# A change to a kernel

A Trainium2 kernel in raw Bass. Each change is traced through the code before it is run; then its result is given, and at the end why.

## The inputs

From the reference program:

~~~python
D_MODEL = 1024
BATCH = 1
SEQ = 256
DEPTH = 2
GRID_W = 64
EPS = 1e-6
MLA_HEADS = 8
MLA_Q_LORA = 256
MLA_KV_LORA = 128
MLA_NOPE = 64
MLA_ROPE = 32
MLA_V = 64
MLA_QK = MLA_NOPE + MLA_ROPE
ROPE_THETA = 10000.0
Q_BLOCK = 128
NA_HEADS = 8
NA_HD = 64
NA_KH = 8
NA_KW = 16
IN_COLS = MLA_Q_LORA + MLA_KV_LORA + MLA_ROPE + 3 * NA_HEADS * NA_HD
MIX_WIDTH = MLA_HEADS * MLA_V + NA_HEADS * NA_HD
CONV_W = 31
N_EXPERTS = 64
TOP_K = 8
N_GROUPS = 8
TOPK_GROUPS = 4
D_EXPERT = 256
D_SHARED = 256
ROUTED_SCALE = 2.5
MOE_BLOCK = 256
kernel_name = "hybrid_mla_natten_conformer_moe_encoder"
_drawn_inputs = setup_inputs
def setup_inputs(seed: int = 0) -> dict:
    key = jax.random.key(seed)
    ks = iter(jax.random.split(key, 48))
    D = D_MODEL
    n_att = (DEPTH + 1) // 2
    n_conv = DEPTH // 2
    def nrm(shape, scale):
        return jax.random.normal(next(ks), shape, jnp.float32) * scale
    def gain(shape):
        return 1.0 + nrm(shape, 0.1)
    return {
        "x": nrm((BATCH, SEQ, D), 1.0),
        "c": nrm((BATCH, D), 1.0),
        "norm1_w": gain((DEPTH, D)),
        "norm2_w": gain((DEPTH, D)),
        "ada_w": nrm((DEPTH, D, 6 * D), 0.5 * D ** -0.5),
        "ada_b": nrm((DEPTH, 6 * D), 0.02),
        "w_in": nrm((n_att, D, IN_COLS), D ** -0.5),
        "q_a_norm_w": gain((n_att, MLA_Q_LORA)),
        "kv_a_norm_w": gain((n_att, MLA_KV_LORA)),
        "w_q_b": nrm((n_att, MLA_Q_LORA, MLA_HEADS * MLA_QK), MLA_Q_LORA ** -0.5),
        "w_kv_b": nrm((n_att, MLA_KV_LORA, MLA_HEADS * (MLA_NOPE + MLA_V)), MLA_KV_LORA ** -0.5),
        "mla_q_norm_w": gain((n_att, MLA_QK)),
        "mla_k_norm_w": gain((n_att, MLA_QK)),
        "na_q_norm_w": gain((n_att, NA_HD)),
        "na_k_norm_w": gain((n_att, NA_HD)),
        "na_rpb": nrm((n_att, NA_HEADS, 2 * NA_KH - 1, 2 * NA_KW - 1), 0.1),
        "w_out": nrm((n_att, MIX_WIDTH, D), MIX_WIDTH ** -0.5),
        "pw1_w": nrm((n_conv, D, 2 * D), D ** -0.5),
        "pw1_b": nrm((n_conv, 2 * D), 0.02),
        "dw_w": nrm((n_conv, CONV_W, D), CONV_W ** -0.5),
        "dw_b": nrm((n_conv, D), 0.02),
        "conv_ln_w": gain((n_conv, D)),
        "conv_ln_b": nrm((n_conv, D), 0.02),
        "pw2_w": nrm((n_conv, D, D), D ** -0.5),
        "pw2_b": nrm((n_conv, D), 0.02),
        "router_w": nrm((DEPTH, D, N_EXPERTS), D ** -0.5),
        "router_b": nrm((DEPTH, N_EXPERTS), 0.01),
        "exp_w_gate": nrm((DEPTH, N_EXPERTS, D, D_EXPERT), D ** -0.5),
        "exp_w_up": nrm((DEPTH, N_EXPERTS, D, D_EXPERT), D ** -0.5),
        "exp_w_down": nrm((DEPTH, N_EXPERTS, D_EXPERT, D), D_EXPERT ** -0.5),
        "sh_w_gate": nrm((DEPTH, D, D_SHARED), D ** -0.5),
        "sh_w_up": nrm((DEPTH, D, D_SHARED), D ** -0.5),
        "sh_w_down": nrm((DEPTH, D_SHARED, D), D_SHARED ** -0.5),
    }
def setup_inputs(seed=0):
    import zlib
    import numpy as np
    out = dict(_drawn_inputs(seed))
    spreads = {}
    factors = {'q_a_norm_w': 2.861,
     'mla_q_norm_w': 2.894,
     'mla_k_norm_w': 2.871,
     'pw1_b': 4.246,
     'dw_b': 3.382,
     'conv_ln_b': 7.346,
     'pw2_b': 3.669}
    for name, (base, spread) in spreads.items():
        noise = np.random.default_rng([zlib.crc32(name.encode()), seed]).standard_normal(out[name].shape)
        drawn = base * np.exp(spread * noise) if base else spread * noise
        out[name] = __import__('jax').numpy.asarray(drawn.astype(out[name].dtype))
    for name, factor in factors.items():
        out[name] = (out[name] * factor).astype(out[name].dtype)
    return out
~~~

## The kernel

This version passes the check below. Parts that the changes do not touch are left out, as marked.

~~~python
from contextlib import ExitStack, contextmanager
import concourse.bass as bass
from concourse import mybir
P = 128
F32 = mybir.dt.float32
F32R = mybir.dt.float32r
I32 = mybir.dt.int32
ALU = mybir.AluOpType
ACT = mybir.ActivationFunctionType
AX = mybir.AxisListType.X
D = 1024
KC = D // P
T = 256
TT = T // P
# ... lines 15 to 18 left out
IN_COLS = Q_LORA + KV_LORA + ROPE + 3 * HEADS * HDV
# ... lines 20 to 51 left out
class Chain:
    def __init__(self, eng, sem):
        self.eng, self.sem, self.n = eng, sem, 0
    def link(self, ins):
        self.n += 1
        ins.then_inc(self.sem, 1)
        self.eng.wait_ge(self.sem, self.n)
def build_encoder(nc, x, c, norm1_w, norm2_w, ada_w, ada_b, w_in, q_a_norm_w, kv_a_norm_w,
# ... lines 60 to 64 left out
    with ctx:
        def sb(name, shape, dt=F32):
            return ctx.enter_context(nc.sbuf_tensor(name, shape, dt))
        banks = [ctx.enter_context(nc.psum_tensor(f"bank{i}", [P, 512], F32)) for i in range(8)]
# ... lines 69 to 71 left out
        hT = sb("hT", [P, KC, T])
# ... lines 73 to 88 left out
        def sem(name):
            s = sem_stack[-1].enter_context(nc.semaphore(phase_tag[0] + name))
            phase_sems.append(s)
            return s
# ... lines 93 to 119 left out
        def norm_sems(tag):
            return {k: sem(f"{tag}_{k}") for k in
# ... lines 122 to 126 left out
        def norm_act(act, s, l, which):
# ... lines 128 to 130 left out
            for j in (1, 3):
                act.wait_ge(s["turned"], j + 1)
                for k in (2 * j, 2 * j + 1):
                    act.activation(hT[:, k, :], banks[j][:, (k % 2) * T:(k % 2 + 1) * T], ACT.Identity,
# ... lines 135 to 139 left out
        def norm_dve(dve, s, l, which):
# ... lines 141 to 146 left out
            for j in (0, 2):
                dve.wait_ge(s["turned"], j + 1)
                for k in (2 * j, 2 * j + 1):
                    dve.tensor_scalar(hT[:, k, :], banks[j][:, (k % 2) * T:(k % 2 + 1) * T],
# ... lines 151 to 158 left out
                if k % 2:
                    last.then_inc(s["turned"], 1)
        def wait_h(eng, s):
            eng.wait_ge(s["h_dve"], 4)
            eng.wait_ge(s["h_act"], 4)
        first_gu = [[sem(f"gate_up_in_l{l}_pair{n}") for n in range(2)] for l in range(2)]
        first_dn = [[sem(f"down_in_l{l}_pair{n}") for n in range(2)] for l in range(2)]
        def load_gate_up(sp, l, u, experts, sems):
            for b in range(2):
                dst = slot(2 * u + b)[:, 0:2 * KC * FF].rearrange("p (m k f) -> p m k f", m=2, k=KC)
                for w, src in enumerate((exp_w_gate, exp_w_up)):
                    sp.dma_start(dst[:, w], src[l, bass.ds(experts[b], 1)].rearrange("o (p k) f -> p (o k) f", k=KC)
                                 ).then_inc(sems[b], 16)
        def load_down(sp, l, u, experts, sems):
            for b in range(2):
                dst = slot(2 * u + b)[:, 2 * KC * FF:].rearrange("p (j n) -> p j n", j=2)
                sp.dma_start(dst, exp_w_down[l, bass.ds(experts[b], 1)].rearrange("o (f j) n -> f (o j) n", j=2)
                             ).then_inc(sems[b], 16)
        def load_first_pair(sp, l, n):
            load_gate_up(sp, l, n, [2 * n, 2 * n + 1], [first_gu[l][n]] * 2)
            load_down(sp, l, n, [2 * n, 2 * n + 1], [first_dn[l][n]] * 2)
        ada_in = [sem(f"ada_in{i}") for i in range(3)]
        ada_done, row_copied, row_stored = sem("ada_done"), sem("row_copied"), sem("row_stored")
        mod_in, ab_step, c_rep_ready = sem("mod_in"), sem("ab_step"), sem("c_rep_ready")
        row0 = gate_bc[:, 0:ADA_N // 4]
        c_rep0 = gate_bc[:, 512:768].rearrange("p (k m) -> p k m", k=KC)
        nw = small[:, 208:240].rearrange("p (w l k) -> p w l k", w=2, l=2)
        bcol = small[:, 240:336].rearrange("p (l j k) -> p l j k", l=2, j=6)
        mcol = small[:, 336:432].rearrange("p (l j k) -> p l j k", l=2, j=6)
        csil = small[:, 432:440]
        mod_groups = mod_dram.rearrange("l (j q n) -> (l j) q n", j=ADA_G, q=4)
        def ada_buf(n):
            return slot(2 if n >= 4 * KC else 3)[:, n % 3 * ADA_N:(n % 3 + 1) * ADA_N]
        def load_units(sp, n0, n1):
            for n in range(n0, n1):
                g, k = divmod(n, KC)
                l, j = divmod(g, ADA_G)
                if n >= 3:
                    sp.wait_ge(ada_done, n - 2)
                sp.dma_start(ada_buf(n),
                             ada_w[l].rearrange("(p k) n -> p k n", k=KC)[:, k, j * ADA_N:(j + 1) * ADA_N]
                             ).then_inc(ada_in[n % 3], 16)
        def multiply_units(pe, n0, n1, bank, c_rep):
            for n in range(n0, n1):
                g, k = divmod(n, KC)
                if k == 0 and g:
                    pe.wait_ge(row_copied, g)
                pe.wait_ge(ada_in[n % 3], 16 * (n // 3 + 1))
                for q in range(4):
                    last = pe.matmul(bank[32 * q:32 * q + 32, :], c_rep[:, k, :],
                                     ada_buf(n)[:, 512 * q:512 * q + 512], start=(k == 0), stop=(k == KC - 1))
                last.then_inc(ada_done, 1)
        def row_out(act, g, bank, row):
            act.wait_ge(ada_done, KC * (g + 1))
            if g:
                act.wait_ge(row_stored, 16 * g)
            act.copy(row, bank[:, :]).then_inc(row_copied, 1)
            act.wait_ge(row_copied, g + 1)
            act.dma_start(mod_groups[g], row[0:97:32, :]).then_inc(row_stored, 16)
        def load_mod(act, l, j0, j1, groups):
            act.wait_ge(row_stored, 16 * groups)
            with nc.allow_non_contiguous_dma("vectors by (p, k)"):
                act.dma_start(mcol[:, l, j0:j1], mod_dram[l, j0 * D:j1 * D].rearrange("(j p k) -> p j k", p=P, k=KC)
                              ).then_inc(mod_in, 16)
        def affine(dve, own, l, which):
            own.eng = dve
            j = slice(3 * which, 3 * which + 2)
            own.link(dve.tensor_tensor(mcol[:, l, j], mcol[:, l, j], bcol[:, l, j], ALU.add))
            own.link(dve.scalar_tensor_tensor(AB[:, l, which, 0], mcol[:, l, 3 * which + 1], 1.0, nw[:, which, l],
                                              ALU.add, ALU.mult))
            own.link(dve.tensor_copy(AB[:, l, which, 1], mcol[:, l, 3 * which]))
        c_in, con_in, x_in, vec_in = sem("c_in"), sem("con_in"), sem("x_in"), sem("vec_in")
        c_silu = sem("c_silu")
        toe_zeroed, toe_in, toe_stored = sem("toe_zeroed"), sem("toe_in"), sem("toe_stored")
        vecs_in = sem("vecs_in")
        win_in, wqkv_in = sem("win_in"), sem("wqkv_in")
        ccol = small[:, 8:16]
        QK_AT = TT * IN_COLS + TT * 384 + 3 * T
        toe = W[0:HEADS * RPB_H, QK_AT + GRID_W * GRID_W:QK_AT + GRID_W * GRID_W + TOE + 1]
        skew = W[0:HEADS * RPB_H, QK_AT:QK_AT + GRID_W * GRID_W].rearrange("p (c k) -> p c k", c=GRID_W)
        toe_skewed = sem("toe_skewed")
        WIN = ring[:, 0:KC * IN_COLS].rearrange("p (k n) -> p k n", k=KC)
        WQB = ring[:, KC * IN_COLS:KC * IN_COLS + 2 * 768].rearrange("p (k n) -> p k n", k=2)
        WKVB = ring[:, KC * IN_COLS + 1536:KC * IN_COLS + 1536 + D]
        own_ab = [None]
        with nc.Block() as block:
            @block.sync
            def _(sp):
                with nc.allow_non_contiguous_dma("vectors by (p, k)"):
                    sp.dma_start(ccol, pk(c[0, :])).then_inc(c_in, 16)
                load_units(sp, 0, 3)
                sp.dma_start(con[:, :], consts).then_inc(con_in, 16)
                load_units(sp, 3, KC)
                sp.dma_start(X[:, :, :], x[0].rearrange("(t p) d -> p t d", p=P)).then_inc(x_in, 16)
                wv = w_in[0].rearrange("(p k) n -> p k n", k=KC)
                for k in range(0, KC, 2):
                    if k == 2:
                        sp.wait_ge(mod_in, 16)
                    sp.dma_start(WIN[:, k:k + 2, :], wv[:, k:k + 2, :]).then_inc(win_in, 16)
            @block.gpsimd
            def _(pool):
                pool.memset(eps_half[:, :], -0.5)
                pool.memset(toe, 0.0).then_inc(toe_zeroed, 1)
                pool.wait_ge(toe_zeroed, 1)
                pool.dma_start(toe[:, GRID_W - NA_KW:GRID_W - NA_KW + RPB_W],
                               na_rpb[0].rearrange("h i j -> (h i) j")).then_inc(toe_in, 16)
                pool.wait_ge(toe_in, 16)
            @block.scalar
            def _(act):
                act.wait_ge(c_in, 16)
                act.activation(csil, ccol, ACT.Silu).then_inc(c_silu, 1)
                with nc.allow_non_contiguous_dma("vectors by (p, k)"):
                    act.dma_start(nw[:, 0], norm1_w.rearrange("l (p k) -> p l k", k=KC)).then_inc(vec_in, 16)
                    act.dma_start(nw[:, 1], norm2_w.rearrange("l (p k) -> p l k", k=KC)).then_inc(vec_in, 16)
                    for l in range(2):
                        act.dma_start(bcol[:, l], ada_b[l].rearrange("(j p k) -> p j k", p=P, k=KC)
                                      ).then_inc(vec_in, 16)
                row_out(act, 0, banks[7], row0)
                load_mod(act, 0, 0, 2, 1)
            @block.vector
            def _(dve):
                own = own_ab[0] = Chain(dve, ab_step)
                dve.wait_ge(c_silu, 1)
                dve.tensor_copy(c_rep0, csil.unsqueeze(2).broadcast_to([P, KC, 32])).then_inc(c_rep_ready, 1)
                dve.wait_ge(toe_in, 16)
                last = toe[:, GRID_W - 1:TOE]
                by_query = bass.AP(tensor=last.tensor, offset=last.offset,
                                   ap=[list(last.ap[0]), [-1, GRID_W], [1, GRID_W]])
                dve.tensor_copy(skew, by_query).then_inc(toe_skewed, 1)
                dve.wait_ge(vec_in, 64)
                dve.wait_ge(mod_in, 16)
                affine(dve, own, 0, 0)
            @block.tensor
            def _(pe):
                pe.wait_ge(c_rep_ready, 1)
                multiply_units(pe, 0, KC, banks[7], c_rep0)
        def attention():
            ns = norm_sems("attn_norm")
            wout_in = sem("wout_in")
            bias_in, bias_ready, gate_in, gate_ready = sem("bias_in"), sem("bias_ready"), sem("gate_in"), sem("gate_ready")
            proj_done, proj_dve, proj_act = sem("proj_done"), sem("proj_dve"), sem("proj_act")
            lat_sq, lat_ms, lat_rstd, lat_n, lat_T, cT_dve, cT_act = (
                sem(n) for n in ("lat_sq", "lat_ms", "lat_rstd", "lat_n", "lat_T", "cT_dve", "cT_act"))
            qkv_done, q_out, kv_out = sem("qkv_done"), sem("q_out"), sem("kv_out")
            hd_sq, hd_ms, hd_rstd, hd_ready, hdT, hdT_dve, hdT_act = (
                sem(n) for n in ("hd_sq", "hd_ms", "hd_rstd", "hd_ready", "hdT", "hdT_dve", "hdT_act"))
            s_done, nm_ready, exp_done, pT_done, pT_ready, pv_done = (
                sem(n) for n in ("s_done", "nm_ready", "exp_done", "pT_done", "pT_ready", "pv_done"))
            cat_ready, catT_done, catT_dve, catT_act, mix_done = (
                sem(n) for n in ("cat_ready", "catT_done", "catT_dve", "catT_act", "mix_done"))
            at_dve = sem("at_dve")
            wpos[0] = 0
            proj = carve(TT * IN_COLS).rearrange("p (t n) -> p t n", t=TT)
            CQN = carve(TT * 384).rearrange("p (t n) -> p t n", t=TT)
            cT = carve(3 * T).rearrange("p (c t) -> p c t", c=3)
            assert wpos[0] == QK_AT
            QK = carve(TT * 16 * QK_W).rearrange("p (t r w) -> p t r w", t=TT, r=16)
            V = carve(TT * 512).rearrange("p (t h w) -> p t h w", t=TT, h=HEADS)
            SQ = carve(16 * QK_W)
            CAT = carve(TT * D).rearrange("p (t d) -> p t d", t=TT)
            turned_at = carve(1024)
            rope_a = turned_at[:, 0:512].rearrange("p (r w) -> p r w", r=16)
            rope_b = turned_at[:, 512:1024].rearrange("p (r w) -> p r w", r=16)
            qkw = carve(2 * QK_W).rearrange("p (a w) -> p a w", a=2)
            naw = carve(2 * HDV).rearrange("p (a w) -> p a w", a=2)
            qaw = carve(Q_LORA)
            kvaw = carve(KV_LORA)
            Pr = W[:, TT * IN_COLS:TT * IN_COLS + 1536]
            assert TT * 384 + 3 * T == 1536
            prob = Pr[:, 0:1024].rearrange("p (b q k) -> p b q k", b=2, q=2)
            logit = SQ[:, 0:1024].rearrange("p (b q k) -> p b q k", b=2, q=2)
            probT = turned_at.rearrange("p (b c q) -> p b c q", b=2, c=2)
            assert KC * IN_COLS + 1536 + D <= 3 * SLOT_W
            WOUT = ring[:, 0:KC * D].rearrange("p (k n) -> p k n", k=KC)
            BIAS = ring[:, KC * D:KC * D + TT * HEADS * T].rearrange("p (t h k) -> p t h k", t=TT, h=HEADS)
# ... lines 334 to 336 left out
            catT = hT
# ... lines 338 to 346 left out
            PROJ_COLS = [(0, NA0)] + [(NA0 + 512 * i, 512) for i in range(3)]
            proj_bank = [[4, 5, 6, 0], [1, 2, 3, 4]]
# ... lines 349 to 351 left out
            UNITS_AFTER = [0, 2, 3, 3, 2, 2, 2, 2]
# ... lines 353 to 358 left out
            def square_heads(act, n):
                t, v, w, _, latent = HD[n]
                if n >= 2:
                    act.wait_ge(hd_ms, n - 1)
                if latent:
                    act.wait_ge(q_out, 3 * (t + 1))
                    act.wait_ge(kv_out, 4 * (t + 1))
                else:
                    act.wait_ge(proj_dve, 2 * (t + 1))
                    act.wait_ge(proj_act, 2 * t + 1)
                act.activation(hd_square[n % 2][:, 0:16 * w].rearrange("p (r w) -> p r w", r=16), v, ACT.Square
                               ).then_inc(hd_sq, 1)
            def head_means(dve, own, n):
                _, _, w, _, _ = HD[n]
                dve.wait_ge(hd_sq, n + 1)
                own.link(dve.tensor_reduce(hd_ss[n % 2], hd_square[n % 2][:, 0:16 * w]
                                           .rearrange("p (r w) -> p r w", r=16), AX, ALU.add))
                dve.tensor_scalar(hd_m[n % 2], hd_ss[n % 2], 1.0 / w, EPS, ALU.mult, ALU.add).then_inc(hd_ms, 1)
            def scale_heads(dve, own, n):
                t, v, w, wt, latent = HD[n]
                dve.wait_ge(hd_rstd, n + 1)
                if not latent:
                    dve.wait_ge(proj_act, 2 * t + 1)
                own.link(dve.tensor_tensor(v, v, hd_r[n % 2].unsqueeze(2).broadcast_to([P, 16, w]), ALU.mult))
                v4 = v.rearrange("p (a r) w -> p a r w", a=2)
                last = dve.tensor_tensor(v4, v4, wt.unsqueeze(2).broadcast_to([P, 2, 8, w]), ALU.mult)
                if latent:
                    own.link(last)
                    co = con[:, C_COS + t * ROPE:C_COS + (t + 1) * ROPE]
                    si = con[:, C_SIN + t * ROPE:C_SIN + (t + 1) * ROPE]
                    h2 = ROPE // 2
                    tail = v[:, :, NOPE:QK_W]
                    dve.tensor_tensor(rope_a, tail, co.unsqueeze(1).broadcast_to([P, 16, ROPE]), ALU.mult)
                    dve.tensor_tensor(rope_b[:, :, 0:h2], tail[:, :, h2:ROPE],
                                      si[:, 0:h2].unsqueeze(1).broadcast_to([P, 16, h2]), ALU.mult)
                    own.link(dve.tensor_tensor(rope_b[:, :, h2:ROPE], tail[:, :, 0:h2],
                                               si[:, h2:ROPE].unsqueeze(1).broadcast_to([P, 16, h2]), ALU.mult))
                    last = dve.tensor_tensor(tail, rope_a, rope_b, ALU.add)
                last.then_inc(hd_ready, 1)
            TURN = list(range(8, 12)) + list(range(8))
            def turned_to(i):
                g = TURN[i]
                if g < 8:
                    return QKT[:, 2 * g:2 * g + 2, :], banks[i % 6][0:QK_W, :].rearrange("p (r t) -> p r t", r=2)
                return NT[:, 2 * (g - 8):2 * (g - 8) + 2, :], banks[i % 6][:, :].rearrange("p (r t) -> p r t", r=2)
            with nc.Block() as block:
                @block.sync
                def _(sp):
                    load_units(sp, KC, 2 * KC)
                    sp.dma_start(WQB, w_q_b[0].rearrange("(k p) n -> p k n", k=2)).then_inc(wqkv_in, 16)
                    sp.dma_start(WKVB, w_kv_b[0]).then_inc(wqkv_in, 16)
                    load_units(sp, 2 * KC, MOD_END)
                    sp.wait_ge(proj_done, 8)
                    sp.wait_ge(toe_stored, 16)
                    for t in range(TT):
                        for r2 in range(2):
                            r = 2 * t + r2
                            for h in range(HEADS):
                                src = toe_v[h, NA_KH - 1 - r:NA_KH - 1 - r + ROWS].rearrange("r c k -> c r k")
                                sp.dma_start(BIAS[64 * r2:64 * r2 + 64, t, h, :].rearrange("p (r c) -> p r c", r=ROWS),
                                             src).then_inc(bias_in, 16)
                    sp.dma_start(WOUT, w_out[0].rearrange("(k p) n -> p k n", k=KC)).then_inc(wout_in, 16)
                    sp.wait_ge(bias_in, 16 * 2 * TT * HEADS)
                    sp.wait_ge(s_done, 2 * HEADS)
                    load_first_pair(sp, 0, 1)
                @block.gpsimd
                def _(pool):
                    norm_pool(pool, ns)
                    with nc.allow_non_contiguous_dma("rows for every partition"):
                        pool.dma_start(qkw[:, 0], mla_q_norm_w[0].partition_broadcast(P)).then_inc(vecs_in, 16)
                        pool.dma_start(qkw[:, 1], mla_k_norm_w[0].partition_broadcast(P)).then_inc(vecs_in, 16)
                        pool.dma_start(naw[:, 0], na_q_norm_w[0].partition_broadcast(P)).then_inc(vecs_in, 16)
                        pool.dma_start(naw[:, 1], na_k_norm_w[0].partition_broadcast(P)).then_inc(vecs_in, 16)
                        pool.dma_start(qaw, q_a_norm_w[0].partition_broadcast(P)).then_inc(vecs_in, 16)
                        pool.dma_start(kvaw, kv_a_norm_w[0].partition_broadcast(P)).then_inc(vecs_in, 16)
                    pool.wait_ge(toe_skewed, 1)
                    pool.wait_ge(win_in, 64)
                    pool.dma_start(toe_dram, skew).then_inc(toe_stored, 16)
                    for n in range(len(HD)):
                        pool.wait_ge(hd_ms, n + 1)
                        pool.tensor_tensor(hd_r[n % 2], hd_m[n % 2], eps_half[:, 0:16], ALU.pow).then_inc(hd_rstd, 1)
                        if n == 0:
                            pool.wait_ge(lat_ms, 1)
                            pool.tensor_tensor(lat_r, lat_m, eps_half[:, 0:4].rearrange("p (t a) -> p t a", t=2),
                                               ALU.pow).then_inc(lat_rstd, 1)
                    pool.wait_ge(bias_in, 16 * 2 * TT * HEADS)
                    for t in range(TT):
                        v = BIAS[:, t].rearrange("p h (r c) -> p (h r) c", r=ROWS)
                        pool.tensor_tensor(v, v, con[:, C_WIN:C_WIN + GRID_W].unsqueeze(1)
                                           .broadcast_to([P, HEADS * ROWS, GRID_W]), ALU.add).then_inc(bias_ready, 1)
                @block.scalar
                def _(act):
                    act.wait_ge(x_in, 16)
                    norm_act(act, ns, 0, 0)
                    for t in range(TT):
                        for n in (1, 3):
                            act.wait_ge(proj_done, 4 * t + n + 1)
                            c0, w = PROJ_COLS[n]
                            act.copy(proj[:, t, c0:c0 + w], banks[proj_bank[t][n]][:, 0:w]).then_inc(proj_act, 1)
                        if t == 0:
                            square_heads(act, 0)
                        row_out(act, t + 1, banks[7], row0)
                    act.wait_ge(hd_ms, 1)
                    for t in range(TT):
                        act.wait_ge(proj_dve, 2 * t + 1)
                        act.activation(SQ[:, 0:Q_LORA] if t == 0 else SQ[:, 512:512 + Q_LORA], proj[:, t, 0:Q_LORA],
                                       ACT.Square, accum_out=lat_ss[:, t, 0:1]).then_inc(lat_sq, 1)
                        act.activation(SQ[:, 256:384] if t == 0 else SQ[:, 768:896], proj[:, t, Q_LORA:Q_LORA + KV_LORA],
                                       ACT.Square, accum_out=lat_ss[:, t, 1:2]).then_inc(lat_sq, 1)
                    act.wait_ge(toe_stored, 16)
                    act.wait_ge(lat_T, 2)
                    act.copy(cT[:, 2, :], banks[6][:, 0:T]).then_inc(cT_act, 1)
                    square_heads(act, 1)
                    for t in range(TT):
                        for b in range(2):
                            act.wait_ge(qkv_done, 4 * t + 3 + b)
                            v = banks[kv_bank[t][b]][:, :].rearrange("p (h w) -> p h w", h=4)
                            act.copy(QK[:, t, 8 + 4 * b:12 + 4 * b, 0:NOPE], v[:, :, 0:NOPE]).then_inc(kv_out, 1)
                            act.copy(V[:, t, 4 * b:4 * b + 4, :], v[:, :, NOPE:NOPE + HDV]).then_inc(kv_out, 1)
                        square_heads(act, 2 + t)
                    row_out(act, 3, banks[7], row0)
                    for i in range(1, 12, 2):
                        act.wait_ge(hdT, i + 1)
                        act.copy(*turned_to(i)).then_inc(hdT_act, 1)
                    def turned(g):
                        act.wait_ge(pT_done, g + 1)
                        if g >= 2:
                            act.wait_ge(pv_done, g - 1)
                        act.copy(probT[:, g % 2], banks[2 + g % 2][:, :].rearrange("p (c q) -> p c q", c=2)
                                 ).then_inc(pT_ready, 1)
                    for g in range(16):
                        act.wait_ge(nm_ready, g + 1)
                        if g >= 2:
                            act.wait_ge(pT_done, g - 1)
                        for q in range(2):
                            src = banks[g % 2][:, q * T:(q + 1) * T] if g < 8 else logit[:, g % 2, q, :]
                            last = act.activation(prob[:, g % 2, q, :], src, ACT.Exp, bias=nmx[:, g, q:q + 1],
                                                  scale=SC_MLA if g < 8 else 1.0, accum_out=sums[:, q, g:g + 1])
                        last.then_inc(exp_done, 1)
                        if g:
                            turned(g - 1)
                    turned(15)
                    load_mod(act, 0, 3, 5, 4)
                    load_mod(act, 1, 0, 2, 4)
                    act.dma_start(gate_bc[:, :], mod_dram[0, 2 * D:3 * D].partition_broadcast(P)).then_inc(gate_in, 16)
                    act.wait_ge(pv_done, 16)
                    act.dma_start(W[:, 0:D], ada_b[0, 2 * D:3 * D].partition_broadcast(P)).then_inc(gate_in, 16)
                    for j in (1, 3):
                        act.wait_ge(catT_done, j + 1)
                        act.copy(catT[:, 2 * j:2 * j + 2, :], banks[j][:, :].rearrange("p (k t) -> p k t", k=2)
                                 ).then_inc(catT_act, 1)
                @block.vector
                def _(dve):
# ... lines 512 to 514 left out
                    for t in range(TT):
                        for n in (0, 2):
                            dve.wait_ge(proj_done, 4 * t + n + 1)
                            c0, w = PROJ_COLS[n]
                            if t == 0 and n == 0:
                                dve.wait_ge(ns["turned"], 4)
                            dve.tensor_copy(proj[:, t, c0:c0 + w], banks[proj_bank[t][n]][:, 0:w]).then_inc(proj_dve, 1)
# ... lines 522 to 527 left out
                    dve.tensor_scalar(lat_m[:, :, 1], lat_ss[:, :, 1], 1.0 / KV_LORA, EPS, ALU.mult,
                                      ALU.add).then_inc(lat_ms, 1)
                    dve.wait_ge(lat_rstd, 1)
                    for t in range(TT):
                        dve.scalar_tensor_tensor(CQN[:, t, 0:Q_LORA], proj[:, t, 0:Q_LORA], lat_r[:, t, 0:1], qaw,
                                                 ALU.mult, ALU.mult)
                        dve.scalar_tensor_tensor(CQN[:, t, Q_LORA:384], proj[:, t, Q_LORA:384], lat_r[:, t, 1:2], kvaw,
                                                 ALU.mult, ALU.mult).then_inc(lat_n, 1)
                    dve.wait_ge(toe_stored, 16)
                    dve.wait_ge(lat_T, 1)
                    dve.tensor_copy(cT[:, 0:2, :], banks[5][:, :].rearrange("p (c t) -> p c t", c=2)).then_inc(cT_dve, 1)
                    head_means(dve, own, 1)
                    scale_heads(dve, own, 1)
                    for t in range(TT):
                        qf = QK[:, t, 0:8, :].rearrange("p r w -> p (r w)")
                        for b, w in ((0, 512), (1, 256)):
                            dve.wait_ge(qkv_done, 4 * t + 1 + b)
                            dve.tensor_copy(qf[:, 512 * b:512 * b + w], banks[q_bank[t][b]][:, 0:w]).then_inc(q_out, 1)
                        dve.tensor_copy(QK[:, t, 8:16, NOPE:QK_W],
                                        proj[:, t, 384:NA0].unsqueeze(1).broadcast_to([P, 8, ROPE])).then_inc(q_out, 1)
                    dve.wait_ge(con_in, 16)
                    for t in range(TT):
                        head_means(dve, own, 2 + t)
                    for t in range(TT):
                        scale_heads(dve, own, 2 + t)
                    for i in range(0, 12, 2):
                        dve.wait_ge(hdT, i + 1)
                        dve.tensor_copy(*turned_to(i)).then_inc(hdT_dve, 1)
                    def heads_out(kind):
                        dve.wait_ge(pv_done, 8 * (kind + 1))
                        own.link(dve.reciprocal(rsum[:, :, 8 * kind:8 * kind + 8], sums[:, :, 8 * kind:8 * kind + 8]))
                        for q in range(2):
                            dve.tensor_tensor(
                                CAT[:, q, 512 * kind:512 * kind + 512].rearrange("p (h w) -> p h w", h=8),
                                banks[4 + 2 * q + kind][:, :].rearrange("p (h w) -> p h w", h=8),
                                rsum[:, q, 8 * kind:8 * kind + 8].unsqueeze(2).broadcast_to([P, 8, HDV]),
                                ALU.mult).then_inc(cat_ready, 1)
                    for g in range(16):
                        dve.wait_ge(s_done, g + 1)
                        sv = banks[g % 2][:, :].rearrange("p (q k) -> p q k", q=2)
                        if g < 8:
                            own.link(dve.tensor_reduce(mx[:, g], sv, AX, ALU.max))
                            dve.tensor_scalar(nmx[:, g], mx[:, g], -SC_MLA, None, ALU.mult).then_inc(nm_ready, 1)
                        else:
                            if g == 8:
                                dve.wait_ge(bias_ready, 2)
                            else:
                                dve.wait_ge(exp_done, g - 1)
                            own.link(dve.scalar_tensor_tensor(logit[:, g % 2], sv, SC_NA, BIAS[:, :, g - 8, :],
                                                              ALU.mult, ALU.add))
                            own.link(dve.tensor_reduce(mx[:, g], logit[:, g % 2], AX, ALU.max))
                            dve.tensor_scalar(nmx[:, g], mx[:, g], -1.0, None, ALU.mult).then_inc(nm_ready, 1)
                        if g == 10:
                            heads_out(0)
                    heads_out(1)
                    for j in (0, 2):
                        dve.wait_ge(catT_done, j + 1)
                        dve.tensor_copy(catT[:, 2 * j:2 * j + 2, :], banks[j][:, :].rearrange("p (k t) -> p k t", k=2)
                                        ).then_inc(catT_dve, 1)
                    dve.wait_ge(mod_in, 48)
                    affine(dve, own_ab[0], 0, 1)
                    affine(dve, own_ab[0], 1, 0)
                    dve.wait_ge(gate_in, 32)
                    own.link(dve.tensor_tensor(gate_bc[:, :], gate_bc[:, :], W[:, 0:D], ALU.add))
                    for t in range(TT):
                        for h in range(2):
                            dve.wait_ge(mix_done, 2 * t + h + 1)
                            cols = slice(512 * h, 512 * h + 512)
                            tmp = W[:, D + 512 * (2 * t + h):D + 512 * (2 * t + h + 1)]
                            own.link(dve.tensor_tensor(tmp, banks[4 + 2 * t + h][:, :], gate_bc[:, cols], ALU.mult))
                            dve.tensor_tensor(X[:, t, cols], X[:, t, cols], tmp, ALU.add)
                @block.tensor
# ... lines 600 to 618 stand in the diff
                    for t in range(TT):
                        pe.wait_ge(lat_n, t + 1)
                        for ch in range(2):
                            last = pe.transpose(banks[5][:, ch * T + t * P:ch * T + (t + 1) * P],
                                                CQN[:, t, ch * P:(ch + 1) * P], ident)
                    last.then_inc(lat_T, 1)
                    for t in range(TT):
                        last = pe.transpose(banks[6][:, t * P:(t + 1) * P], CQN[:, t, 2 * P:3 * P], ident)
                    last.then_inc(lat_T, 1)
                    pe.wait_ge(wqkv_in, 32)
                    pe.wait_ge(cT_dve, 1)
                    pe.wait_ge(cT_act, 1)
                    pe.wait_ge(proj_dve, 4)
                    pe.wait_ge(proj_act, 4)
                    for t in range(TT):
                        for b, w in ((0, 512), (1, 256)):
                            for k in range(2):
                                last = pe.matmul(banks[q_bank[t][b]][:, 0:w], cT[:, k, t * P:(t + 1) * P],
                                                 WQB[:, k, 512 * b:512 * b + w], start=(k == 0), stop=(k == 1))
                            last.then_inc(qkv_done, 1)
                        for b in range(2):
                            if t and b:
                                pe.wait_ge(q_out, 1)
                            pe.matmul(banks[kv_bank[t][b]][:, :], cT[:, 2, t * P:(t + 1) * P],
                                      WKVB[:, 512 * b:512 * b + 512], start=True, stop=True).then_inc(qkv_done, 1)
                    multiply_units(pe, 3 * KC + 3, MOD_END, banks[7], c_rep0)
                    pe.wait_ge(q_out, 6)
                    pe.wait_ge(kv_out, 8)
                    pe.wait_ge(hd_ready, 2)
                    for i, g in enumerate(TURN):
                        if i >= 6:
                            if i % 2:
                                pe.wait_ge(hdT_act, (i - 5) // 2)
                            else:
                                pe.wait_ge(hdT_dve, (i - 4) // 2)
                        if g == 0:
                            pe.wait_ge(hd_ready, 4)
                        for r in range(2):
                            for t in range(TT):
                                if g < 8:
                                    src = QK[:, t, 2 * g + r, :]
                                else:
                                    c0 = NA0 + (2 * (g - 8) + r) * P
                                    src = proj[:, t, c0:c0 + P]
                                last = pe.transpose(banks[i % 6][0:QK_W if g < 8 else P,
                                                                 r * T + t * P:r * T + (t + 1) * P], src, ident)
                        last.then_inc(hdT, 1)
                    pe.wait_ge(hdT_act, 6)
                    pe.wait_ge(hdT_dve, 6)
                    pe.wait_ge(row_copied, 4)
                    def scores(g):
                        if g >= 2:
                            pe.wait_ge(exp_done, g - 1)
                        for q in range(2):
                            if g < 8:
                                lhs, rhs = QKT[:, g, q * P:(q + 1) * P], QKT[:, 8 + g, :]
                            else:
                                h = g - 8
                                b = 64 * (h % 2)
                                lhs, rhs = NT[b:b + 64, h // 2, q * P:(q + 1) * P], NT[b:b + 64, 4 + h // 2, :]
                            last = pe.matmul(banks[g % 2][:, q * T:(q + 1) * T], lhs, rhs, start=True, stop=True)
                        last.then_inc(s_done, 1)
                    def values(g):
                        pe.wait_ge(pT_ready, g + 1)
                        kind, h = g // 8, g % 8
                        for q in range(2):
                            for kt in range(2):
                                v = V[:, kt, h, :] if kind == 0 else \
                                    proj[:, kt, NA0 + 1024 + h * HDV:NA0 + 1024 + (h + 1) * HDV]
                                last = pe.matmul(banks[4 + 2 * q + kind][:, h * HDV:(h + 1) * HDV],
                                                 probT[:, g % 2, kt, q * P:(q + 1) * P], v,
                                                 start=(kt == 0), stop=(kt == 1))
# ... lines 691 to 723 left out
        stored = sem("stored")
        def moe(l):
# ... lines 726 to 731 left out
            (router_in, gate_in, consts_set, logits_done, score_ready, mask_ready, hb_done, hb_hi, hb_lo,
# ... lines 733 to 735 left out
             uT_done, uT_ready, d_done, o_hi, o_lo, sc_done, y_done, gated) = (sem(n) for n in names)
            x_done = [sem(f"x_done{t}") for t in range(TT)]
            gu_in = [sem(f"gate_up_in{i}") for i in range(4)]
            dn_in = [sem(f"down_in{i}") for i in range(4)]
# ... lines 740 to 808 left out
            with nc.Block() as block:
# ... lines 810 to 1056 left out
                def _(pe):
# ... lines 1058 to 1071 left out
                    for t in range(TT):
                        for k in range(KC):
                            last = pe.matmul(banks[4][:, t * E_N:(t + 1) * E_N], hT[:, k, t * P:(t + 1) * P],
                                             RW[:, k, :], start=(k == 0), stop=(k == KC - 1))
                    last.then_inc(logits_done, 1)
                    for g in range(4):
                        for k in range(4):
                            kk = 4 * (g % 2) + k
                            last = pe.transpose(banks[g][:, k * P:(k + 1) * P],
                                                hT[:, kk, (g // 2) * P:(g // 2 + 1) * P], ident)
                        last.then_inc(hb_done, 1)
                    def shared_gate_up(t):
                        for k in range(KC):
                            last = pe.matmul(banks[6 + t][:, :], hT[:, k, t * P:(t + 1) * P], gu(shared, k),
# ... lines 1086 to 1224 left out
        pw1_in, pw2_in = sem("pw1_in"), sem("pw2_in")
# ... lines 1226 to 1233 left out
        def conv():
# ... lines 1235 to 1237 left out
            (cvec_in, gate_in, bias_in, pads_clear, pw1_done, sig_ready, glu_ready, tap_done, diag_ready, diag_used, y_act, mean_done,
             cen_ready, csq_ready, var_done, var_ready, rs_ready, yn_ready, act_ready, pw2_done, own_dve,
             ones_set) = (sem(n) for n in names)
# ... lines 1241 to 1256 left out
            S = hT
# ... lines 1258 to 1263 left out
            with nc.Block() as block:
                @block.sync
                def _(sp):
                    with nc.allow_non_contiguous_dma("vectors by (p, k), rows for every partition"):
                        sp.dma_start(b1, pw1_b[0].rearrange("(s p k) -> p s k", s=2, k=KC)).then_inc(cvec_in, 16)
                        sp.dma_start(taps, dw_w[0].rearrange("w (p k) -> p w k", k=KC)).then_inc(cvec_in, 16)
                        for a, src in enumerate((dw_b, conv_ln_w, conv_ln_b)):
# ... lines 1271 to 1391 left out
                def _(pe):
# ... lines 1393 to 1395 left out
                    for m in range(KC):
                        for s in range(2):
                            for k in range(KC):
                                last = pe.matmul(banks[m][:, s * T:(s + 1) * T], PW1(k)[:, s * D + m:(s + 1) * D:KC],
                                                 hT[:, k, :], start=(k == 0), stop=(k == KC - 1))
# ... lines 1401 to 1405 left out
                    for i in range(PE_TAPS):
# ... lines 1407 to 1409 left out
                        if i % every == every - 1 or i == PE_TAPS - 1:
                            n = MOD_FIRST + i // every
                            multiply_units(pe, n, n + 1, banks[3], c_rep)
# ... lines 1413 to 1422 left out
                    multiply_units(pe, MOD_MID, MOD_MID + 3, banks[3], c_rep)
# ... lines 1424 to 1427 left out
                    multiply_units(pe, MOD_MID + 3, MOD_END, banks[3], c_rep)
# ... lines 1429 to 1493 left out
~~~

## The check

Each version is built for the chip and then run in the instruction-level simulator with its race detector on. The run must end, and the outputs must be finite and agree with the reference within bounds. A version can fail by a data race, a semaphore race, a deadlock, NaN or inf, wrong values, a read of memory that it has not written, or a refusal by the build. The simulator fills memory that was never written with NaN and refuses most reads of bytes that still belong to an earlier tile.

## Change 1, to the kernel above

~~~diff
--- before.py
+++ after.py
@@ -600,19 +600,26 @@
                 def _(pe):
                     norm_pe(pe, ns)
                     wait_h(pe, ns)
-                    pe.wait_ge(win_in, 64)
                     unit = KC
-                    for t in range(TT):
+                    for c in range(KC // 2):
+                        pe.wait_ge(win_in, 16 * (c + 1))
                         for n, (c0, w) in enumerate(PROJ_COLS):
-                            if t and n == 3:
-                                pe.wait_ge(proj_dve, 1)
-                            for k in range(KC):
-                                last = pe.matmul(banks[proj_bank[t][n]][:, 0:w], hT[:, k, t * P:(t + 1) * P],
+                            for k in (2 * c, 2 * c + 1):
+                                last = pe.matmul(banks[proj_bank[0][n]][:, 0:w], hT[:, k, 0:P],
                                                  WIN[:, k, c0:c0 + w], start=(k == 0), stop=(k == KC - 1))
-                            last.then_inc(proj_done, 1)
-                            units = UNITS_AFTER[4 * t + n]
-                            multiply_units(pe, unit, unit + units, banks[7], c_rep0)
-                            unit += units
+                            if c == KC // 2 - 1:
+                                last.then_inc(proj_done, 1)
+                        multiply_units(pe, unit, unit + UNITS_AFTER[c], banks[7], c_rep0)
+                        unit += UNITS_AFTER[c]
+                    for n, (c0, w) in enumerate(PROJ_COLS):
+                        if n == 3:
+                            pe.wait_ge(proj_dve, 1)
+                        for k in range(KC):
+                            last = pe.matmul(banks[proj_bank[1][n]][:, 0:w], hT[:, k, P:2 * P],
+                                             WIN[:, k, c0:c0 + w], start=(k == 0), stop=(k == KC - 1))
+                        last.then_inc(proj_done, 1)
+                        multiply_units(pe, unit, unit + UNITS_AFTER[4 + n], banks[7], c_rep0)
+                        unit += UNITS_AFTER[4 + n]
                     multiply_units(pe, 3 * KC, 3 * KC + 3, banks[7], c_rep0)
                     pe.wait_ge(proj_act, 1)
                     pe.wait_ge(proj_dve, 2)
~~~

### Trace

1. The diff has one hunk, in the tensor engine's part of `attention()`.
 - The line `pe.wait_ge(win_in, 64)` goes. In its place `pe.wait_ge(win_in, 16 * (c + 1))` stands at the head of a new loop `for c in range(KC // 2)`, giving thresholds 16, 32, 48, 64.
 - Token tile 0 (`hT[:, k, 0:P]`) is projected chunk by chunk: k = 2c and 2c+1 for each of the four column groups, into banks 4, 5, 6, 0. `proj_done` rises only at c = 3.
 - The `multiply_units` calls on bank 7 follow each chunk with `UNITS_AFTER[c]`.
 - Token tile 1 (`hT[:, k, P:2 * P]`) keeps the old order, into banks 1, 2, 3, 4, with `pe.wait_ge(proj_dve, 1)` before n = 3 and `UNITS_AFTER[4 + n]`.

2. PSUM groups in tile 0. Four accumulation groups are now open together. `proj_bank[0]` is `[4, 5, 6, 0]`, so each group has its own bank. `start=(k == 0)` is true only at c = 0, first k, once per bank; `stop` comes at k = 7, c = 3. The Trainium skill's PSUM page says `first_mm` clears the bits of the bank it writes and only that bank, so four groups in four banks do not clear one another. The interleaved unit matmuls use bank 7. The order per bank is k = 0, 1, then 2, 3, then 4, 5, then 6, 7, so the sum is complete and unchanged.

3. Does writing bank 0 earlier, at c = 0, overtake a reader? The norm leaves its transposes in banks 0 to 3. `wait_h(pe, ns)` waits for `h_dve` 4 and `h_act` 4 before the loop, and the vector engine reads banks 0 and 2 to make its four hT pieces. That wait still precedes every projection matmul, which settles bank 0. Banks 4, 5 and 6 have no printed earlier user in this block; `norm_pe` is left out.

4. Bank 4 reuse. Tile 1, n = 3 writes bank 4. Its first content is read by the vector copy for t = 0, n = 0, which raises `proj_dve` to 1. The retained wait asks for 1. Banks 1, 2, 3 were norm banks, covered by `wait_h`.

5. `proj_done` counts. At c = 3 the four groups finish n = 0, 1, 2, 3 in order, giving 1, 2, 3, 4. Tile 1 gives 5 to 8. The consumers wait for `4 * t + n + 1`: vector 1, 3, 5, 7 and scalar 2, 4, 6, 8. The sync engine waits for 8 before overwriting WIN with BIAS. All values match the groups they name.

6. Units. `UNITS_AFTER` is `[0, 2, 3, 3, 2, 2, 2, 2]`. Tile 0 runs units 8 to 15: none at c = 0, 8 and 9 at c = 1, 10 to 12 at c = 2, 13 to 15 at c = 3. Tile 1 runs 16 to 23. Then `multiply_units(pe, 3 * KC, ...)` begins at 24, as before.

7. Can the new order close a cycle?
 - Unit 8 has g = 1, k = 0 and waits for `row_copied` 1, given by `row_out(act, 0, ...)` in the first block.
 - Unit 16 waits for `row_copied` 2. The scalar engine gives that after `proj_done` 4, `proj_dve` 2 through `square_heads(act, 0)`, and `ada_done` 16. PE has issued all of those by the end of c = 3: `proj_done` 4 before the units, `ada_done` 16 after unit 15.
 - The loads wait for `ada_done` n − 2, so unit 8's load needs 6 and unit 15's needs 13. All are reached in order.
 - The WIN loads need only `mod_in` 16 from the first block, which does not depend on this loop.
 No deadlock appears.

8. Now the chunk waits. The writers are in the first block on the sync queue: `for k in range(0, KC, 2)` with `sp.dma_start(WIN[:, k:k + 2, :], wv[:, k:k + 2, :]).then_inc(win_in, 16)`. That is four DMAs, A (k 0,1), B (2,3), C (4,5), D (6,7), all adding to the one semaphore `win_in`. Does anything order one completion before the next one's increments? Between A and B stands `sp.wait_ge(mod_in, 16)`, which concerns another DMA, on the scalar queue, and says nothing about A landing. Between B, C and D there is no wait, so the three are in flight together.

9. What does each threshold prove? At c = 1 the wait is `win_in >= 32`, and PE then reads WIN[:, 2] and WIN[:, 3], bytes of B. The Trainium skill's DMA page says a DMA's 16 counts come from up to 16 engines that finish independently, completion is not FIFO per issuing engine, and two DMAs in flight on one semaphore can satisfy a wait for the first with the second's counts. For example A gives 16, B gives 12, C gives 4: 32 is reached with four engines' share of B missing. At c = 0 the value 16 may include counts of B, as A is not known to be complete when B starts. Only 64 proves everything, and that is what the removed line asked.

10. Does another printed wait close this before the reads? `norm_pe` and `wait_h` concern hT. The scalar engine waits for `x_in`, which covers the DMA of X issued before WIN, not WIN itself. The gpsimd queue has `pool.wait_ge(win_in, 64)`, but that orders `toe_dram` and does not feed PE before c = 0, 1, 2. Unit 8's `ada_in` wait comes after the c = 1 reads. The boundary between the two `nc.Block()`s is a possible closer, but no printed line shows it waiting for outstanding DMAs, and the later block still waits for `x_in`, `con_in` and `win_in` itself. The suspicion stands.

11. Contrast within the kernel: `ada_in` uses three semaphores in rotation, a load reusing one only after `ada_done`; `vec_in` is waited at its full 64, `wqkv_in` at 32, `bias_in` at its total. The new partial thresholds on `win_in` break that pattern.

12. Operand legality: `hT[:, k, 0:P]`, `hT[:, k, P:2 * P]` and the WIN slices have the old shapes and partitions. Nothing for the build to refuse is visible.

13. Weighing. Arithmetic, banks, unit counts and liveness close. What remains is a wait at 16 or 32 on one semaphore fed by four unordered DMAs, which different increments can meet. The unsafe read of WIN is a consequence of the same fault, so a data race is the second label. The forecast is a semaphore race on `win_in`. The main doubt is whether the block boundary settles the DMAs, or same-queue completions are taken as ordered.

Verdict before the run: it fails with a semaphore race (chance of passing: 12 in 100).

### Result

The version failed with a semaphore race.

~~~text
SemaphoreRace: PE (I-751) waits for semaphore $126 win_in >= 16, which can be met by SP (I-68) (incremented it to 16) and also by SP (I-72) (incremented it to 64): on hardware the wait may pass after either.
~~~

## Trying a fix

Steps 8 and 9 found this fault. I-68 and I-72 are two of the WIN loads of SP, which share `win_in`; the total after I-72 is 64, and `win_in >= 16` may pass on either. Each chunk needs its own count, so that its wait names one load, and the pool wait must cover all four.

~~~diff
--- before.py
+++ after.py
@@ -232,5 +232,5 @@
         toe_zeroed, toe_in, toe_stored = sem("toe_zeroed"), sem("toe_in"), sem("toe_stored")
         vecs_in = sem("vecs_in")
-        win_in, wqkv_in = sem("win_in"), sem("wqkv_in")
+        win_in, wqkv_in = [sem(f"win_in{i}") for i in range(KC // 2)], sem("wqkv_in")
         ccol = small[:, 8:16]
         QK_AT = TT * IN_COLS + TT * 384 + 3 * T
@@ -255,5 +255,5 @@
                     if k == 2:
                         sp.wait_ge(mod_in, 16)
-                    sp.dma_start(WIN[:, k:k + 2, :], wv[:, k:k + 2, :]).then_inc(win_in, 16)
+                    sp.dma_start(WIN[:, k:k + 2, :], wv[:, k:k + 2, :]).then_inc(win_in[k // 2], 16)
             @block.gpsimd
             def _(pool):
@@ -433,5 +433,6 @@
                         pool.dma_start(kvaw, kv_a_norm_w[0].partition_broadcast(P)).then_inc(vecs_in, 16)
                     pool.wait_ge(toe_skewed, 1)
-                    pool.wait_ge(win_in, 64)
+                    for loaded in win_in:
+                        pool.wait_ge(loaded, 16)
                     pool.dma_start(toe_dram, skew).then_inc(toe_stored, 16)
                     for n in range(len(HD)):
@@ -603,5 +604,5 @@
                     unit = KC
                     for c in range(KC // 2):
-                        pe.wait_ge(win_in, 16 * (c + 1))
+                        pe.wait_ge(win_in[c], 16)
                         for n, (c0, w) in enumerate(PROJ_COLS):
                             for k in (2 * c, 2 * c + 1):
~~~

Each of the four semaphores has one load that adds 16, and PE waits for that full count before it reads WIN pieces 2c and 2c + 1. Tile 1 starts after all four waits, and the pool still waits for all the loads. Three more semaphores are taken, and the total in use is not fully printed. A left-out user of `win_in` would break the build. Both are unlikely, and the banks and unit counts close. Chance of passing: 88 in 100.

The patched version passed the check.

The run confirms that one semaphore per load, each waited for at its full 16, satisfies the checker; the patched version was not run on a chip. The patch cures the fault and keeps the chunked tile 0, in which each chunk waits only for its own load. The three added semaphores fit. The loop in the pool part keeps the order that the old wait for 64 gave, and no run tested that hunk alone. No other printed place needs mending.

## Why change 1 failed

A wait for part of the total of a semaphore fed by several DMAs is a race when increments that it did not count are ordered neither after the wait nor after those that it counted. The Trainium skill's DMA page supplies the ground: engines finish independently, so loads in flight together can fill a count early. The removed wait for the full total protected these lines.

By that page a chip could be harmed too: matmuls could read WIN rows that have not landed (not run).

The trace in hindsight. The forecast was right, and for the right cause. Steps 8 and 9 decided it, and both hold; the sum worked in step 9 recounts. Step 7 reaches `proj_dve` 2 "through `square_heads(act, 0)`", which rests on the left-out `HD`. It also counts `proj_dve` 2 among what PE has issued. That is not so: the vector engine raises it, after `proj_done` 1 and 3, which PE gives at c = 3, so that wait closes no cycle. Steps 3 and 4 leave part of the norm unseen. The result settles step 13's doubt: neither the block boundary nor the shared queue satisfied the checker. The second label, a data race on WIN, was not reported by any run; in the patched version each chunk's wait covers the rows that it reads.

To carry over. When a wait for the full total of a semaphore fed by several DMAs is split into partial thresholds, check for each threshold that every increment it does not count is ordered after the wait, or after the increments that it counts. Otherwise give the loads that one wait covers a semaphore of their own and wait for its full count. A shared issuing queue does not order completions.
